# A change to a kernel

A Trainium2 kernel in raw Bass. Each change is traced through the code before it is run; then its result is given, and at the end why.

## The inputs

From the reference program:

~~~python
D_MODEL = 1024
BATCH = 1
SEQ = 512
DEPTH = 2
N_A = DEPTH // 2
N_B = DEPTH - N_A
D_FF = 2816
NORM_EPS = 1e-6
RW_HEAD_DIM = 64
RW_HEADS = D_MODEL // RW_HEAD_DIM
LORA_DECAY = 64
LORA_ICLR = 64
LORA_GATE = 160
RW_GN_EPS = 64e-5
NSA_HEADS = 16
NSA_GROUPS = 4
HEADS_PER_GROUP = NSA_HEADS // NSA_GROUPS
HEAD_DIM = D_MODEL // NSA_HEADS
L_CMP = 32
D_CMP = 16
L_SEL = 64
N_SEL = 16
WINDOW = 512
CMP_HIDDEN = 256
Q_BLK = 32
ROPE_THETA = 10000.0
FORCE_SCORE = 1e6
NEG_INF = -1e30
kernel_name = 'rwkv7_nsa_yoco_macaron'
~~~

The reference program's inputs, by name, type and shape:

~~~text
x: float32 [1, 512, 1024]
norm_ffn1: float32 [2, 1024]
ffn1_w_gate: float32 [2, 1024, 2816]
ffn1_w_up: float32 [2, 1024, 2816]
ffn1_w_down: float32 [2, 2816, 1024]
norm_mix: float32 [2, 1024]
norm_ffn2: float32 [2, 1024]
ffn2_w_gate: float32 [2, 1024, 2816]
ffn2_w_up: float32 [2, 1024, 2816]
ffn2_w_down: float32 [2, 2816, 1024]
rw_mu: float32 [1, 6, 1024]
rw_w_rkv: float32 [1, 3, 1024, 1024]
rw_w0: float32 [1, 1024]
rw_w_lora_a: float32 [1, 1024, 64]
rw_w_lora_b: float32 [1, 64, 1024]
rw_a0: float32 [1, 1024]
rw_a_lora_a: float32 [1, 1024, 64]
rw_a_lora_b: float32 [1, 64, 1024]
rw_g_lora_a: float32 [1, 1024, 160]
rw_g_lora_b: float32 [1, 160, 1024]
rw_k_k: float32 [1, 1024]
rw_k_a: float32 [1, 1024]
rw_r_k: float32 [1, 16, 64]
rw_gn_w: float32 [1, 1024]
rw_gn_b: float32 [1, 1024]
rw_w_o: float32 [1, 1024, 1024]
kv_norm: float32 [1024]
kv_w: float32 [1024, 1536]
kv_k_norm: float32 [3, 64]
cmp_pos_k: float32 [32, 64]
cmp_k_w1: float32 [2048, 256]
cmp_k_w2: float32 [256, 64]
cmp_pos_v: float32 [32, 64]
cmp_v_w1: float32 [2048, 256]
cmp_v_w2: float32 [256, 64]
nsa_w_q: float32 [1, 1024, 1072]
nsa_q_norm: float32 [1, 64]
nsa_w_o: float32 [1, 1024, 1024]
~~~

## The kernel

This version passes the check below. Parts that the changes do not touch are left out, as marked.

~~~python
from contextlib import ExitStack
import numpy as np
import concourse.bass as bass
from concourse import mybir
ALU = mybir.AluOpType
ACT = mybir.ActivationFunctionType
AX = mybir.AxisListType
F32 = mybir.dt.float32
F32R = mybir.dt.float32r
P = 128
T = 512
D = 1024
ND = D // P
# ... lines 14 to 19 left out
def fp(view):
    return view.bitcast(F32)
# ... lines 22 to 61 left out
        def _(sp):
            for sem in s.values():
                sp.sem_clear(sem)
# ... lines 65 to 78 left out
def load_unit(sp, s, core, slot, count, source, cols=None):
# ... lines 80 to 82 left out
def split_unit(dve, s, core, slot, rounds, count, k, m=P, cols=None):
# ... lines 84 to 92 left out
    nc.vector.tensor_tensor(lo, raw, fp(hi), ALU.subtract).then_inc(s["w_ready"], 1)
# ... lines 94 to 107 left out
def sum_squares(core, pool, s, sq="sq", sq_sum="sq_sum"):
    for d in range(ND):
# ... lines 110 to 112 left out
        before = core.sq_sum[:] if d else core.zero[:, 0:1].to_broadcast([P, T])
        core.nc.gpsimd.tensor_tensor(core.sq_sum[:], core.sq[:, d % 2], before, ALU.add).then_inc(s[sq_sum], 1)
    pool.wait_ge(s[sq_sum], ND)
class Norm:
# ... lines 117 to 123 left out
    def scalar(self, act):
        core, s = self.core, self.s
        A = core.nc.scalar.activation
        for d in range(ND):
            A(self.hi[:, d], core.x[:, d], ACT.Copy, scale=self.gain[:, d:d + 1]).then_inc(s["h_hi"], 1)
# ... lines 129 to 131 left out
        A(self.ms[:], self.p_ms[:], ACT.Sqrt, scale=1.0 / D, bias=core.eps[:, 0:1]).then_inc(s["ms"], 1)
    def vector_low(self, dve, tiles):
        for d in tiles:
            dve.wait_ge(self.s["h_hi"], d + 1)
            self.core.nc.vector.scalar_tensor_tensor(out=self.lo[:, d], in0=self.core.x[:, d], scalar=self.gain[:, d:d + 1],
                                                     in1=fp(self.hi[:, d]), op0=ALU.mult, op1=ALU.subtract).then_inc(self.s["h_lo"], 1)
# ... lines 138 to 152 left out
def ffn(core, tag, x_gain, w_gate, w_up, w_down, ahead):
# ... lines 154 to 158 left out
    with ExitStack() as ctx:
        s, sb, ps = open_stage(core, ctx, tag, FFN_SEMS)
        open_ring(core, sb)
        gated = sb("gated", [P, T])
# ... lines 163 to 170 left out
        block = ctx.enter_context(nc.Block())
        @block.sync
        def _(sp):
            unit = 0
            for f0, nf in groups:
                skip = 1 if f0 == 0 else 0
                with sp.Fori(0, nf // 2 - skip) as i:
                    for j in range(4):
                        w = gate if j % 2 == 0 else up
                        src = w[:, :, bass.ds(2 * P * i + (f0 + 2 * skip + j // 2) * P, P)]
                        load_unit(sp, s, core, j, 4 * i + (unit + 4 * skip + j), src)
                unit += 2 * nf
                with sp.Fori(0, ND // 4) as i:
                    for j in range(4):
                        src = down[:, f0:f0 + nf, bass.ds(4 * P * i + j * P, P)]
                        load_unit(sp, s, core, j, 4 * i + (unit + j), src)
                unit += ND
            sp.wait_ge(s["w_ready"], done(unit - 1))
            load_ahead(sp, core, ahead)
        @block.vector
        def _(dve):
# ... lines 192 to 201 left out
            for f0, nf in groups:
# ... lines 203 to 214 left out
                for d in range(ND):
# ... lines 216 to 218 left out
                    nc.vector.scalar_tensor_tensor(out=core.x[:, d], in0=p_down[:, d % 2], scalar=0.5, in1=core.x[:, d],
                                                   op0=ALU.mult, op1=ALU.add).then_inc(s["x_done"], 1)
# ... lines 221 to 270 left out
        def _(act):
            act.sem_inc(s["silu"], 1)
            norm.scalar(act)
            ftile = 0
            for f0, nf in groups:
                with act.Fori(0, nf // 2) as i:
                    for j in range(2):
                        f = 2 * i + (ftile + j)
                        act.wait_ge(s["gate"], f + 1)
                        act.wait_ge(s["act32"], f + 1)
                        nc.scalar.activation(gated[:], gsc[:, j], ACT.Silu).then_inc(s["silu"], 1)
                        act.wait_ge(s["act32"], f + 2)
                        act.sem_inc(s["ready"], 1)
                        nc.scalar.activation(flat(ahi[:, one(2 * i + j)]), act32[:], ACT.Copy).then_inc(s["a_hi"], 1)
                ftile += nf
            square_tiles(core, act, s, ("x_done", 2 + (len(groups) - 1) * ND + 1))
        @block.gpsimd
        def _(pool):
# ... lines 289 to 292 left out
            for f0, nf in groups:
                with pool.Fori(0, nf // 2) as i:
                    for j in range(2):
# ... lines 296 to 299 left out
                        nc.gpsimd.tensor_tensor(act32[:], gated[:], usc[:, j], ALU.mult).then_inc(s["act32"], 1)
                        pool.wait_ge(s["a_hi"], f + 1)
                        pool.sem_inc(s["ready"], 1)
                        nc.gpsimd.tensor_tensor(flat(alo[:, one(2 * i + j)]), act32[:], flat(fp(ahi[:, one(2 * i + j)])),
                                                ALU.subtract).then_inc(s["a_lo"], 1)
# ... lines 305 to 311 left out
def mix_project(core, tag, rkv, lora):
# ... lines 313 to 317 left out
    for name, _, units in PASSES:
# ... lines 319 to 327 left out
    with ExitStack() as ctx:
# ... lines 329 to 339 left out
        block = ctx.enter_context(nc.Block())
# ... lines 341 to 353 left out
        def _(sp):
            for name, _, n in PASSES:
                def load(unit, slot, rounds, e, j):
                    if isinstance(unit, int) and unit < SLOTS:
                        return
                    if name in MAIN:
                        src = wide[MAIN.index(name)][:, :, bass.ds(e * P, P)]
                    else:
                        m = widths[name][j]
                        src = narrow[name].rearrange("(k p) e -> p k e", p=P)[:, :, j * P:j * P + m]
                    load_unit(sp, s, core, slot, unit, src, cols(name, src.shape[2]))
                units_of(sp, name, load, unrolled=True)
            sp.wait_ge(s["w_ready"], done(sum(n for _, _, n in PASSES) - 1))
            load_ahead(sp, core, first_units(ins["rw_w_o"][0]))
        @block.vector
        def _(dve):
# ... lines 370 to 372 left out
            def mix_tile(name, m, slot, d):
# ... lines 374 to 377 left out
                nc.vector.tensor_tensor(dx[slot % 2][:], flat(hd[:, :, 0:T]), flat(hd[:, :, 1:T + 1]),
                                        ALU.subtract).then_inc(s["dx"], 1)
                dve.wait_ge(s["dx"], m + 1)
                dve.wait_ge(s["mix_lo"], m + 1)
                nc.vector.scalar_tensor_tensor(out=mix32[:, slot], in0=dx[slot % 2][:], scalar=mu,
                                               in1=flat(hd[:, :, 1:T + 1]), op0=ALU.mult, op1=ALU.add).then_inc(s["mix32"], 1)
# ... lines 384 to 394 left out
            for name, _, n in PASSES:
                def step(unit, slot, rounds, e, j):
                    m = P if name in MAIN else widths[name][j]
                    if not (isinstance(unit, int) and unit == 0):
                        split_unit(dve, s, core, slot, rounds, unit, ND, m, cols(name, m))
                    for b, other in enumerate(beside.get(name, [])):
                        made = len(beside[name])
                        mix_tile(other, e * made + (began[name] + b), (made * j + b) % 4, e)
                units_of(dve, name, step, unrolled=True)
        @block.scalar
        def _(act):
# ... lines 406 to 408 left out
            nc.scalar.activation(ms[:], p_ms[:], ACT.Sqrt, scale=1.0 / D, bias=core.eps[:, 0:1]).then_inc(s["ms"], 1)
            def round_tile(name, m, slot, d):
                act.wait_ge(s["mix32"], m + 1)
                dst = mhi[:, buf[name], d] if isinstance(d, int) else flat(mhi[:, buf[name], one(d)])
                nc.scalar.activation(dst, mix32[:, slot], ACT.Copy).then_inc(s["mix_hi"], 1)
            for d in range(ND):
                round_tile("r", d, d % 4, d)
            for name, _, n in PASSES:
                def step(unit, slot, rounds, e, j):
# ... lines 418 to 421 left out
                    if name in MAIN:
# ... lines 423 to 425 left out
                        nc.scalar.activation(staged[:, turn], p_out[:, slot], ACT.Copy).then_inc(s["out"], 1)
# ... lines 427 to 429 left out
                    else:
                        m = widths[name][j]
                        act.wait_ge(s["pad"], 1)
                        func = {"lw": ACT.Tanh, "la": ACT.Copy, "lg": ACT.Sigmoid}[name]
                        out = lora["lg"][0:m, j] if name == "lg" else lora["wa"][cols(name, m), 0]
                        nc.scalar.activation(out, p_out[cols(name, m), slot], func).then_inc(s["out"], 1)
                units_of(act, name, step)
# ... lines 437 to 439 left out
        def _(pool):
            pool.sem_inc(s["mix_lo"], 4)
            pool.sem_inc(s["st0"], 16)
            pool.sem_inc(s["st1"], 16)
            def low_tile(name, m, slot, d):
                pool.wait_ge(s["mix_hi"], m + 5)
                if isinstance(d, int):
                    dst, hi = mlo[:, buf[name], d], fp(mhi[:, buf[name], d])
                else:
                    dst, hi = flat(mlo[:, buf[name], one(d)]), flat(fp(mhi[:, buf[name], one(d)]))
                nc.gpsimd.tensor_tensor(dst, mix32[:, slot], hi, ALU.subtract).then_inc(s["mix_lo"], 1)
            for d in range(ND):
                low_tile("r", d, d % 4, d)
            for name in MAIN:
                def step(unit, slot, rounds, e, j):
                    for b, other in enumerate(beside[name]):
                        made = len(beside[name])
                        low_tile(other, e * made + (began[name] + b), (made * j + b) % 4, e)
                units_of(pool, name, step)
        @block.tensor
        def _(pe):
            pe.sem_inc(s["w_free"], SLOTS)
            nc.tensor.matmul(p_ms[:], core.ones[:], core.sq_sum[:], start=True, stop=True).then_inc(s["ms_mm"], 1)
            for name, _, n in PASSES:
                if name in complete:
                    pe.wait_ge(s["mix_lo"], complete[name] + 4)
                def step(unit, slot, rounds, e, j):
                    pe.wait_ge(s["w_ready"], done(unit))
                    pe.wait_ge(s["out"], unit + 1)
                    for k in range(ND):
                        if name == "r" and j == 0:
                            pe.wait_ge(s["mix_lo"], k + 5)
                        mm = three_passes(core, p_out[:, slot], slot, k, mhi[:, buf[name], k], mlo[:, buf[name], k],
                                          k == 0, k == ND - 1)
                    mm.then_inc(s["w_free"], 1)
                units_of(pe, name, step)
    close_stage(core, s)
PAIR_EVENTS = {
# ... lines 478 to 484 stand in the diff
    "chain": 6, "state": 6, "y_mm": 1, "yadd": 1, "cen": 1, "sqy": 1, "dev": 1, "var": 1, "lny": 1, "rs": 1,
    "yn": 2, "gated": 1, "yhi": 1, "pair": 1,
}
C = 64
NC_ = T // C
NT = T // P
KAPPA = float(np.exp(-0.5))
LEVELS = (2, 4, 8, 16, 32)
LN_SCALE = 2.0 ** 16
W0H, A0H, KK, HKA, OKA, RK, GNW, GNB = range(8)
A0, A1, DB, TB, P0, P1, KB, EB = range(8)
def recurrence(core, tag, rkv, lora, yhi, ylo):
    nc, ins = core.nc, core.ins
    with ExitStack() as ctx:
        s, sb, ps = open_stage(core, ctx, tag, list(PAIR_EVENTS) + ["consts", "pv", "zeroed"])
        def at(eng, p, name, k):
            if 0 <= p < ND:
                eng.wait_ge(s[name], p * PAIR_EVENTS[name] + k)
# ... lines 503 to 510 left out
        halves = sb("halves", [P, 1])
        pv = sb("pv", [P, ND, 8])
        r, k, v = row("r"), row("k"), row("v")
        wab, gb = sb("wab", [P, P]), sb("gb", [P, 2, P])
        sg, cum, ce = row("sg"), row("cum"), row("ce")
        cc = cum
        ta = row("ta")
        tw = sg
        ctr, qs = sb("ctr", [P, NC_]), sb("qs", [P, NC_])
        q = [sb(f"q{n}", [P, NC_]) for n in range(4)]
        eex, ep, em = ce, sg, cc
        sqk, kk0, kf, a1 = (row(n) for n in ("sqk", "kk0", "kf", "a1"))
        inv, kp = sqk, kf
        kk, beta = kk0, a1
        rk = core.sq_sum
        bon, gsb = ([row(f"{name}{n}") for n in range(4)] for name in ("bon", "gsb"))
# ... lines 527 to 540 left out
        dev, yn = row("dev"), row("yn")
        bank = ps("bank", [P, 8, T])
        block = ctx.enter_context(nc.Block())
# ... lines 544 to 551 left out
        def parity_banks(banks, span):
            return bank[:, banks, span].rearrange("p b (t c) -> p b t c", c=C)
        quarters = [(b, h) for b in range(2) for h in range(2)]
        def side(h, b):
            return half(b if h == 0 else 1 - b)
        HALF = slice(0, NT * C)
        @block.sync
        def _(sp):
            rows = lambda c, p: rkv[c].rearrange("(e p) t -> e p t", p=P)[p]
# ... lines 561 to 567 stand in the diff
                sp.dma_start(wab[0:C], ins["rw_w_lora_b"][0][:, span]).then_inc(s["wab"], 16)
                sp.dma_start(wab[C:P], ins["rw_a_lora_b"][0][:, span]).then_inc(s["wab"], 16)
                if p == 0:
                    sp.wait_ge(s["zeroed"], 1)
                at(sp, p - 1, "gp", 1)
                sp.dma_start(gb[:, 0], ins["rw_g_lora_b"][0][0:P, span]).then_inc(s["gbl"], 16)
                sp.dma_start(gb[0:32, 1], ins["rw_g_lora_b"][0][P:P + 32, span]).then_inc(s["gbl"], 16)
                at(sp, p - 1, "vturn", 1)
                at(sp, p - 1, "bon", 1)
                sp.dma_start(v[:], rows(2, p)).then_inc(s["lv"], 16)
                at(sp, p - 1, "rk", 1)
                at(sp, p - 1, "tilde", 4)
# ... lines 580 to 586 left out
        def _(pe):
# ... lines 588 to 597 left out
            def gate(p):
                at(pe, p, "gbl", 32)
                at(pe, p, "ta", 1)
# ... lines 601 to 608 left out
            def bonus(p):
                at(pe, p, "rk", 1)
                at(pe, p, "gsb", 1)
                mm(bank[:, P1], core.head_ones[:], rk[:], start=True, stop=True).then_inc(s["bsum"], 1)
            def scores(p):
                A = ar[p % 2]
                at(pe, p, "tilde", 4)
# ... lines 616 to 633 left out
                at(pe, p, "clip", 1)
                at(pe, p, "bon", 1)
# ... lines 636 to 695 left out
            def outer(p):
# ... lines 697 to 716 left out
                at(pe, p + 1, "clip", 1)
                at(pe, p + 1, "bon", 1)
# ... lines 719 to 753 left out
            def step(p):
                ahead = p + 1 < ND
# ... lines 756 to 764 left out
                if ahead:
# ... lines 766 to 771 left out
                if ahead:
# ... lines 773 to 782 left out
                if ahead:
                    values(p + 1)
                product(p, 4)
                if ahead:
# ... lines 787 to 797 left out
            for p in range(ND):
                step(p)
            last = ND - 1
            variance(last - 1)
            for c in range(1, NC_ - 1):
                chain(last, c)
            carried(last, range(1, NC_))
            centered(last)
            variance(last)
        @block.scalar
        def _(act):
            A = nc.scalar.activation
# ... lines 810 to 816 stand in the diff
                at(act, p - 1, "tilde", 4)
                A(tw[:], bank[:, P0], ACT.Tanh, scale=0.5, bias=pv[:, p, W0H:W0H + 1]).then_inc(s["tw"], 1)
                at(act, p, "ap", 1)
# ... lines 820 to 825 stand in the diff
                A(gsb[p % 4][:], bank[:, P1], ACT.Copy).then_inc(s["gsb"], 1)
            def logs(p):
                at(act, p, "clip", 1)
                A(inv[:], sqk[:], ACT.Ln, scale=LN_SCALE).then_inc(s["lnk"], 1)
            def logs_of_output(p):
                if 0 <= p < ND:
                    at(act, p, "var", 1)
                    A(rs, bank[:, EB], ACT.Ln, scale=1.0 / C, bias=core.eps[:, 1:2]).then_inc(s["lny"], 1)
            def roots(p):
                at(act, p, "lnk", 1)
                A(inv[:], inv[:], ACT.Exp, scale=-0.5, bias=half_log[:, 0:1]).then_inc(s["inv"], 1)
            def roots_of_output(p):
                if 0 <= p < ND:
                    at(act, p, "lny", 1)
                    A(rs, rs, ACT.Exp, scale=-0.5).then_inc(s["rs"], 1)
            def decays(p):
                at(act, p, "ce", 1)
                A(eex[:], ce[:], ACT.Exp, scale=-KAPPA).then_inc(s["eex"], 1)
                A(ep[:], cc[:], ACT.Exp, scale=-KAPPA).then_inc(s["ep"], 1)
                A(em[:], cc[:], ACT.Exp, scale=KAPPA).then_inc(s["em"], 1)
                at(act, p, "qsum", 1)
                A(q[p % 4][:], qs[:], ACT.Exp, scale=-KAPPA).then_inc(s["q"], 1)
            def values(p):
                at(act, p, "vturn", 1)
                at(act, p - 2, "within", 1)
                A(line(vtok[p % 2][:]), bank[:, TB], ACT.Copy).then_inc(s["vtok"], 1)
            def turned(p, n):
                at(act, p, "turn", n + 1)
                if n == 0:
                    A(aw[:, :, :, 0], bank[:, TB].rearrange("p (t h c) -> p h t c", t=NT, h=2), ACT.Copy).then_inc(s["tok"], 1)
                else:
                    A(line((btok, ktok)[n - 1][:]), bank[:, TB], ACT.Copy).then_inc(s["tok"], 1)
            def lak_v(p):
                at(act, p, "lakv", 1)
                A(aw[:, :, :, 1], parity_banks(slice(P0, P1 + 1), HALF), ACT.Copy).then_inc(s["aw"], 1)
            def product(p, level):
                at(act, p, "g_mm", level + 1)
                A(blocks[:].rearrange("p h t c -> p h (t c)"), bank[:, A0:A1 + 1, HALF], ACT.Copy).then_inc(s["g"], 1)
            def solved(p):
                at(act, p, "au_mm", 1)
                for h in range(2):
                    A(line(au[h][:]), bank[:, A0 + h], ACT.Copy).then_inc(s["au"], 1)
            def preset(p):
                at(act, p - 1, "au_mm", 1)
                A(factors[:].rearrange("p a h t c -> p (a h t) c"), i64[:].rearrange("p (n c) -> p n c", n=1).to_broadcast([P, 4 * NT, C]),
                  ACT.Copy).then_inc(s["preset"], 1)
            def outer(p):
                at(act, p, "f_mm", 1)
                A(ft[:].rearrange("p (t b) c -> p b t c", b=2), parity_banks(slice(A0, A1 + 1), slice(NT * C, T)), ACT.Copy).then_inc(s["f"], 1)
                at(act, p, "within", 1)
                A(by_parity(ysb), parity_banks(slice(DB, TB + 1), HALF), ACT.Copy).then_inc(s["ysb"], 1)
            def squares(p):
                if 0 <= p < ND:
                    at(act, p, "cen", 1)
                    at(act, p - 1, "yn", 1)
                    A(sqy, bank[:, EB], ACT.Square).then_inc(s["sqy"], 1)
                    A(dev[:], bank[:, EB], ACT.Copy).then_inc(s["dev"], 1)
            def rounded(p):
                if 0 <= p < ND:
                    at(act, p, "gated", 1)
                    A(yhi[:, p], yn[:], ACT.Copy).then_inc(s["yhi"], 1)
            def step(p):
                ahead = p + 1 < ND
                if ahead:
# ... lines 890 to 893 left out
                rounded(p - 3)
                product(p, 1)
                if ahead:
# ... lines 897 to 899 left out
                if ahead:
# ... lines 901 to 905 left out
                if ahead:
# ... lines 907 to 909 left out
                if ahead:
# ... lines 911 to 914 left out
                if ahead:
# ... lines 916 to 918 left out
            act.wait_ge(s["pv"], 2)
# ... lines 920 to 927 left out
            for p in range(ND):
                step(p)
            last = ND - 1
            rounded(last - 2)
            logs_of_output(last - 1)
            roots_of_output(last - 1)
            squares(last)
            rounded(last - 1)
# ... lines 936 to 986 stand in the diff
            TT = V.tensor_tensor
            V.memset(gb[:, 1], 0.0).then_inc(s["zeroed"], 1)
            V.memset(half_log[:], 0.5 * float(np.log(LN_SCALE)))
            V.memset(halves[:], 0.5)
            V.memset(qs[:, NC_ - 1:NC_], 0.0)
            V.memset(resets[:], 1.0).then_inc(s["pv"], 1)
            dve.wait_ge(s["pv"], 1)
            V.memset(resets[:].rearrange("p (c t) -> p c t", t=C)[:, :, 0:1], 0.0)
            for c, name, a in ((W0H, "rw_w0", 0.5), (A0H, "rw_a0", 0.5), (KK, "rw_k_k", 1.0), (HKA, "rw_k_a", 0.5),
                               (RK, "rw_r_k", 1.0), (GNW, "rw_gn_w", 1.0), (GNB, "rw_gn_b", 1.0)):
                V.tensor_scalar(pv[:, :, c], core.vec(name), a, None, ALU.mult)
            V.tensor_scalar(pv[:, :, OKA], core.vec("rw_k_a"), -0.5, 1.0, ALU.mult, ALU.add).then_inc(s["pv"], 1)
            dve.wait_ge(s["pv"], 2)
# ... lines 1000 to 1003 left out
            def key_norm(p):
                at(dve, p, "ssk", 1)
                V.tensor_scalar(sqk[:], bank[:, P0], 1e-24, None, ALU.max).then_inc(s["clip"], 1)
            def sums(p):
                at(dve, p, "sg", 1)
                at(dve, p - 1, "tilde", 4)
                V.tensor_tensor_scan(cum[:], resets[:], sg[:], 0.0, ALU.mult, ALU.add).then_inc(s["cum"], 1)
                at(dve, p, "cum", 1)
                V.tensor_scalar(ctr[:], by_chunk(cum[:])[:, :, C - 1], 0.5, None, ALU.mult).then_inc(s["ctr"], 1)
            def centers(p):
                at(dve, p, "ctr", 1)
                TT(by_chunk(cc[:]), by_chunk(cum[:]), spread(ctr[:]), ALU.subtract).then_inc(s["cc"], 1)
                at(dve, p - 1, "q", 1)
                TT(qs[:, 0:NC_ - 1], ctr[:, 0:NC_ - 1], ctr[:, 1:NC_], ALU.add).then_inc(s["qsum"], 1)
                at(dve, p, "cc", 1)
# ... lines 1019 to 1032 stand in the diff
                TT(ar[p % 2][:, :, 1], tiles(r[:]), tiles(ep[:]), ALU.mult).then_inc(s["tilde"], 1)
            def rows_of_key(p):
                at(dve, p, "em", 1)
                at(dve, p - 1, "turn", 3)
                TT(kt[:], kp[:], em[:], ALU.mult).then_inc(s["tilde"], 1)
                TT(bt[:], beta[:], em[:], ALU.mult).then_inc(s["tilde"], 1)
            def bonus(p):
                at(dve, p, "bsum", 1)
                TT(bon[p % 4][:], bank[:, P1], v[:], ALU.mult).then_inc(s["bon"], 1)
            def scores(p):
                def evict(h):
                    TT(bl[:, h].rearrange("p t a c -> p t (a c)"), tiles(bank[:, A0 + h]), two_masks, ALU.mult).then_inc(s["bl"], 1)
# ... lines 1045 to 1056 left out
            def part(p, level):
                at(dve, p, "bl", 2)
                TT(parts[:, level], bl[:, :, :, 0], merge[:, level].rearrange("p (h t c) -> p h t c", h=1, t=1).to_broadcast([P, 2, NT, C]),
                   ALU.mult).then_inc(s["part"], 1)
            def key_scores(p):
                at(dve, p, "score", 3)
                for h in range(2):
                    TT(kl[:, h].rearrange("p t a c -> p t (a c)"), tiles(bank[:, P0 + h]), two_masks, ALU.mult).then_inc(s["kl"], 1)
            def update(p, level):
                if level < len(LEVELS) - 1:
                    both = factors[:, 0].rearrange("p h t c -> p h (t c)")
                    at(dve, p, "x_mm", level + 1)
                    TT(both, bank[:, A0:A1 + 1, HALF], both, ALU.add).then_inc(s["x"], 1)
                both = factors[:, 1].rearrange("p h t c -> p (h t c)")
                at(dve, p, "xt_mm", level + 1)
                TT(both, bank[:, DB], both, ALU.add).then_inc(s["xt"], 1)
            def outer(p):
                at(dve, p, "f_mm", 1)
                at(dve, p, "f", 1)
                TT(by_parity(rp[:]), parity_banks(slice(A0, A1 + 1), HALF), ar[p % 2][:, :, 1].rearrange("p t (b c) -> p b t c", b=2),
                   ALU.add).then_inc(s["rp"], 1)
                at(dve, p, "z_mm", 1)
                at(dve, p, "q", 1)
                TT(zq[:].rearrange("p (t b) c -> p b t c", b=2), parity_banks(slice(P0, P1 + 1), HALF),
                   q[p % 4][:].rearrange("p (t b a) -> p b t a", b=2, a=1).to_broadcast([P, 2, NT, C]), ALU.mult).then_inc(s["z"], 1)
            def state(p, c):
                if 0 <= p < ND:
# ... lines 1084 to 1086 left out
                    V.scalar_tensor_tensor(out=st[:, c + 1], in0=bank[:, KB, cols(c)], scalar=q[p % 4][:, c:c + 1],
                                           in1=zq[:, c], op0=ALU.mult, op1=ALU.add).then_inc(s["state"], 1)
            def carried(p):
                if 0 <= p < ND:
                    at(dve, p, "ysb", 1)
                    at(dve, p, "y_mm", 1)
                    TT(ysb[:, C:], bank[:, EB, C:], ysb[:, C:], ALU.add).then_inc(s["yadd"], 1)
            def normalized(p):
                if 0 <= p < ND:
                    at(dve, p, "rs", 1)
                    at(dve, p, "dev", 1)
                    at(dve, p - 1, "pair", 1)
                    V.scalar_tensor_tensor(out=yn[:], in0=dev[:], scalar=pv[:, p, GNW:GNW + 1], in1=rs, op0=ALU.mult,
                                           op1=ALU.mult).then_inc(s["yn"], 1)
                    at(dve, p, "yn", 1)
                    V.scalar_tensor_tensor(out=yn[:], in0=yn[:], scalar=pv[:, p, GNB:GNB + 1], in1=bon[p % 4][:], op0=ALU.add,
                                           op1=ALU.add).then_inc(s["yn"], 1)
            def step(p):
                ahead = p + 1 < ND
                scores(p)
# ... lines 1107 to 1112 stand in the diff
                state(p - 1, 2)
                update(p, 1)
                state(p - 1, 3)
                part(p, 3)
# ... lines 1117 to 1122 stand in the diff
                    key_norm(p + 1)
                state(p - 1, 6)
                if ahead:
                    centers(p + 1)
                update(p, 3)
                part(p, 4)
                carried(p - 1)
# ... lines 1130 to 1136 stand in the diff
                    bonus(p + 1)
                    rows_of_key(p + 1)
                outer(p)
# ... lines 1140 to 1157 stand in the diff
    nc = core.nc
    w = weights.rearrange("(k p) e -> p k e", p=P)
    with ExitStack() as ctx:
        s, sb, ps = open_stage(core, ctx, tag, ADD_SEMS)
        open_ring(core, sb)
        p_out = ps("p_out", [P, 2, T])
        block = ctx.enter_context(nc.Block())
        @block.sync
        def _(sp):
            for u in range(SLOTS, ND):
                load_unit(sp, s, core, u % 4, u, w[:, :, u * P:(u + 1) * P])
            sp.wait_ge(s["w_ready"], done(ND - 1))
            load_ahead(sp, core, ahead)
        @block.vector
        def _(dve):
            dve.sem_inc(s["w_ready"], SLOTS)
            dve.sem_inc(s["x_done"], 2)
            for u in range(4):
                split_unit(dve, s, core, u, 0, u, ND)
            for u in range(ND):
                dve.wait_ge(s["w_free"], done(u))
                nc.vector.tensor_tensor(core.x[:, u], core.x[:, u], p_out[:, u % 2], ALU.add).then_inc(s["x_done"], 1)
                if u < ND - 4:
                    split_unit(dve, s, core, u % 4, u // 4 + 1, u + 4, ND)
        @block.tensor
        def _(pe):
            pe.sem_inc(s["w_free"], SLOTS)
            for i in range(ND // 4):
                for j in range(4):
                    pe.wait_ge(s["w_ready"], done(4 * i + j))
                    pe.wait_ge(s["x_done"], 4 * i + (j + 1))
                    for k in range(ND):
                        mm = three_passes(core, p_out[:, j % 2], j, k, yhi[:, k], ylo[:, k], k == 0, k == ND - 1)
                    mm.then_inc(s["w_free"], 1)
        @block.scalar
        def _(act):
            square_tiles(core, act, s, ("x_done", 3))
        @block.gpsimd
        def _(pool):
            sum_squares(core, pool, s)
    close_stage(core, s)
G = 4
KIND = G * C
# ... lines 1201 to 1206 left out
class HeadProjection:
    def __init__(self, core, s, sb, ps, x_gain, weights, units, gains, scale):
        nc = core.nc
        self.core, self.s, self.w, self.units, self.gains, self.scale = core, s, weights.rearrange("(k p) e -> p k e", p=P), units, gains, scale
# ... lines 1211 to 1235 left out
        at = 0
        for u, (kind, m, _, _) in enumerate(self.units):
# ... lines 1238 to 1243 left out
    def vector(self, dve):
        core, s, V = self.core, self.s, self.core.nc.vector
        U = len(self.units)
# ... lines 1247 to 1253 left out
        V.tensor_scalar(self.gain[:], self.gain[:], self.scale, None, ALU.mult).then_inc(s["scaled"], 1)
        self.norm.vector_rstd(dve)
        dve.wait_ge(s["scaled"], 1)
        for u in range(U + 3):
            if self.is_kind(u - 3, "rotate"):
# ... lines 1259 to 1263 left out
                V.tensor_tensor(self.rot[:, r], self.t1[:, r % 2], self.t2[:, r % 2], ALU.add).then_inc(s["rot"], 1)
# ... lines 1265 to 1280 left out
    def tensor(self, pe):
        core, s, T_ = self.core, self.s, self.core.nc.tensor
        U = len(self.units)
# ... lines 1284 to 1321 left out
    def scalar(self, act):
        core, s, A = self.core, self.s, self.core.nc.scalar.activation
        U = len(self.units)
        self.norm.scalar(act)
        for u in range(U + 4):
# ... lines 1327 to 1336 left out
            if self.is_kind(u - 1, "rotate"):
# ... lines 1338 to 1341 left out
                A(self.rs[:, r % 2], self.p_ss[:], ACT.Ln, scale=1.0 / C, bias=core.eps[:, 0:1]).then_inc(s["ln"], 1)
                act.wait_ge(s["ln"], r + 1)
                A(self.rs[:, r % 2], self.rs[:, r % 2], ACT.Exp, scale=-0.5).then_inc(s["rs"], 1)
            if self.is_kind(u - 2, "turn"):
                r = self.index(u - 2)
                act.wait_ge(s["turned"], r + 1)
                A(self.tok[:, r], self.p_swap[:], ACT.Copy).then_inc(s["copied"], 1)
# ... lines 1349 to 1368 left out
def queries(core, tag, gain, weights, q_gain, q_rot, q_plain, gate_logits, ahead):
# ... lines 1370 to 1372 left out
    with ExitStack() as ctx:
        s, sb, ps = open_stage(core, ctx, tag, HEADS_SEMS)
        heads = HeadProjection(core, s, sb, ps, gain, weights, units, [q_gain], C ** -0.5)
        block = ctx.enter_context(nc.Block())
        @block.sync
        def _(sp):
            heads.sync(sp)
            sp.wait_ge(s["w_ready"], done(len(units) - 1))
            load_ahead(sp, core, ahead)
        @block.vector
        def _(dve):
            heads.vector(dve)
        @block.tensor
        def _(pe):
            heads.tensor(pe)
        @block.scalar
        def _(act):
            heads.scalar(act)
            heads.finish(act)
        @block.gpsimd
        def _(pool):
            heads.gpsimd(pool)
    close_stage(core, s)
def shared_kv(core, kv, k_rot, v_tok, k_cmp, v_cmp, ahead):
# ... lines 1397 to 1407 left out
    with ExitStack() as ctx:
# ... lines 1409 to 1413 left out
        NB = G * N_CMP
        tok = [fp(t[:])[:, 0:G] for t in (heads.norm.hi, heads.norm.lo)]
# ... lines 1416 to 1424 left out
        block = ctx.enter_context(nc.Block())
        @block.sync
        def _(sp):
# ... lines 1428 to 1441 left out
            load_ahead(sp, core, ahead)
# ... lines 1443 to 1448 left out
        def _(act):
            heads.scalar(act)
            for which in range(2):
                act.wait_ge(s["h1"], NL * which + NL)
                for t in range(NH):
                    nc.scalar.activation(hid[:, which, t], p_h[:, 2 * which + t, 0:NB], ACT.Gelu_apprx_tanh).then_inc(s["gelu"], 1)
            act.wait_ge(s["c2"], 1)
            nc.scalar.activation(sqc[:], p_o[0:C, 0:NB], ACT.Square).then_inc(s["sqc"], 1)
            act.wait_ge(s["c2"], 2)
            nc.scalar.activation(vc[:], p_h[0:NB, 2, 0:C], ACT.Copy).then_inc(s["vc"], 1)
            act.wait_ge(s["c_ss"], 1)
            nc.scalar.activation(rsc[:], p_ss[0:C, 0:NB], ACT.Ln, scale=1.0 / C, bias=core.eps[0:C, 0:1]).then_inc(s["c_ln"], 1)
            act.wait_ge(s["c_ln"], 1)
            nc.scalar.activation(rsc[:], rsc[:], ACT.Exp, scale=-0.5).then_inc(s["c_rs"], 1)
            heads.finish(act)
# ... lines 1464 to 1492 left out
        def _(dve):
            heads.vector(dve)
            dve.wait_ge(s["pos_turned"], 1)
            nc.vector.tensor_copy(pos[:], p_o[:, 0:2 * NL].rearrange("p (a l) -> p a l", a=2)).then_inc(s["pos_copied"], 1)
            dve.wait_ge(s["pos_copied"], 1)
            dve.wait_ge(s["tok"], 64)
            for n, (which, lp) in enumerate(steps):
                if n >= 4:
                    dve.wait_ge(s["h1"], n - 3)
                src = tok[which][:, :, 2 * lp:2 * lp + CMP_STRIDE * (N_CMP - 1) + 1:CMP_STRIDE]
                nc.vector.tensor_scalar(blk[:, n % 4].rearrange("p (g n) -> p g n", g=G), src,
                                        pos[:, which, lp:lp + 1], None, ALU.add).then_inc(s["blk"], 1)
            dve.wait_ge(s["c_gain"], 16)
            dve.wait_ge(s["c_rs"], 1)
            nc.vector.scalar_tensor_tensor(out=kc[:], in0=p_o[0:C, 0:NB], scalar=c_gain[:, 0:1], in1=rsc[:],
                                           op0=ALU.mult, op1=ALU.mult).then_inc(s["kc"], 1)
        @block.gpsimd
        def _(pool):
            heads.gpsimd(pool)
    close_stage(core, s)
def attention_steps():
    steps, turn = [], None
    for group in range(2):
        for pair in range(2):
# ... lines 1517 to 1524 left out
STEPS = attention_steps()
# ... lines 1526 to 1533 left out
def attention(core, tag, q_plain, q_rot, gate_logits, k_rot, v_tok, k_cmp, v_cmp, yhi, ylo):
    nc, ins = core.nc, core.ins
    U = len(STEPS)
    assert U % 4 == 0
    per_body = {e: sum(st[0] in kinds for st in STEPS) for e, kinds in ATTENTION_EVENTS.items()}
    with ExitStack() as ctx:
        s, sb, ps = open_stage(core, ctx, tag, list(ATTENTION_EVENTS) + ["in0", "in1", "cmp_in0", "cmp_in1", "v_in0", "v_in1", "gl", "consts", "sig", "gt", "gates", "ready",
                                               "split", "rounded"])
        def at(eng, i, name, u):
            kinds = ATTENTION_EVENTS[name]
            whole, u = divmod(u, U)
            count = sum(st[0] in kinds for st in STEPS[:u + 1]) + whole * per_body[name]
            eng.wait_ge(s[name], i * per_body[name] + (per_body[name] + count))
# ... lines 1547 to 1549 left out
        kk = [sb(f"kk{g}", [P, 2, T]) for g in range(2)]
# ... lines 1551 to 1571 left out
        block = ctx.enter_context(nc.Block())
        @block.sync
        def _(sp):
# ... lines 1575 to 1577 left out
            for i in range(2):
                for g in range(2):
                    last = max(u for u, st in enumerate(STEPS) if st[0] != "turn" and st[1] == g)
                    at(sp, i, "o_mm", last - U)
                    it = lambda view: view[one(i)].rearrange
                    keys = k_rot.rearrange("(b e x d) t -> x e d b t", b=2, x=2, d=C)[g][one(i)].rearrange("o d b t -> (o d) b t")
# ... lines 1584 to 1588 left out
                    for h in range(2):
                        sp.dma_start(kk[g][C * h:C * h + C], keys).then_inc(s[f"in{g}"], 16)
# ... lines 1591 to 1599 left out
        def _(pe):
# ... lines 1601 to 1606 left out
            def scores(i, u):
                kind, g, pair, head, t = STEPS[u]
# ... lines 1609 to 1621 left out
                if t == 0:
                    pe.wait_ge(s["split"], 10 * i + (5 * g + 2 * pair + head + 2))
# ... lines 1624 to 1629 left out
            def turn(i, u):
                kind, g, pair, head, t = STEPS[u]
                at(pe, i, "copied_v", u - 1)
                at(pe, i, "copied_a", u - 1)
                if kind == "turn":
                    last = max(w for w in range(U) if STEPS[w] == ("main", g, pair, 1, NT - 1))
# ... lines 1636 to 1650 left out
            def weigh(i, u):
                kind, g, pair, head, t = STEPS[u]
# ... lines 1653 to 1682 left out
        def _(act):
# ... lines 1684 to 1687 left out
            def exps(i, u):
                kind, g, pair, head, t = STEPS[u]
# ... lines 1690 to 1693 left out
                if kind == "cmp":
                    at(act, i, "nmax", u)
                    for t in range(NT):
                        a = A(probs[:, slot, 0, t * N_CMP:(t + 1) * N_CMP], masked[:, slot, t], ACT.Exp,
                              bias=nmax[:, slot, t:t + 1], accum_out=sums[:, u % 4, t:t + 1])
# ... lines 1699 to 1707 left out
            def copy(i, u):
                kind, g, pair, head, t = STEPS[u]
                at(act, i, "turned", u)
                at(act, i, "o_mm", u - 2)
                if kind == "turn":
                    A(flat(yhi[:, one(4 * i + (2 * g + pair))]), bank[:, 4], ACT.Copy).then_inc(s["copied_a"], 1)
                elif kind == "cmp":
                    A(pt[0:N_CMP, u % 2, 0], bank[0:N_CMP, 4], ACT.Copy).then_inc(s["copied_a"], 1)
                else:
                    n = (t + 1) * P
                    A(pt[:, u % 2, 1, 0:n], bank[:, 5, 0:n], ACT.Copy).then_inc(s["copied_a"], 1)
# ... lines 1719 to 1724 left out
        def split_group(eng, unit, n):
# ... lines 1726 to 1729 left out
            unit.tensor_copy(khi[g][:], kk[g][:]).then_inc(s["rounded"], 1)
            eng.wait_ge(s["rounded"], 5 * n + 1)
            unit.tensor_tensor(klo[g][:], kk[g][:], fp(khi[g][:]), ALU.subtract).then_inc(s["split"], 1)
            for h in range(4):
                eng.wait_ge(s["split"], 5 * n + h + 1)
                unit.tensor_copy(q2[g][:, h], qr[g][:, h]).then_inc(s["rounded"], 1)
                eng.wait_ge(s["rounded"], 5 * n + h + 2)
                unit.tensor_tensor(q2[g][C:P, h], qr[g][C:P, h], fp(q2[g][C:P, h]), ALU.subtract).then_inc(s["split"], 1)
        @block.gpsimd
        def _(pool):
            for n in range(1, 4):
                split_group(pool, nc.gpsimd, n)
        @block.vector
        def _(dve):
            V = nc.vector
# ... lines 1745 to 1754 left out
            def maxima(i, u):
                kind, g, pair, head, t = STEPS[u]
# ... lines 1757 to 1760 left out
                if kind == "cmp":
                    V.tensor_tensor(masked[:, slot], bank[:, 2 * slot, 0:NT * N_CMP].rearrange("p (t n) -> p t n", t=NT),
                                    cmp_neg[:], ALU.add).then_inc(s["masked"], 1)
# ... lines 1764 to 1769 left out
            def copy(i, u):
                kind, g, pair, head, t = STEPS[u]
# ... lines 1772 to 1780 left out
            def reciprocals(i, u):
                kind, g, pair, head, t = STEPS[u]
# ... lines 1783 to 1786 left out
            def coefficients(i, u):
                kind, g, pair, head, t = STEPS[u]
# ... lines 1789 to 1794 left out
            def combine(i, u):
                kind, g, pair, head, t = STEPS[u]
# ... lines 1797 to 1837 left out
        block = ctx.enter_context(nc.Block())
        @block.sync
        def _(sp):
            sp.dma_start(core.ident[:], core.consts["c_ident"]).then_inc(s["const"], 16)
            sp.dma_start(core.head_ones[:], core.consts["c_head_ones"]).then_inc(s["const"], 16)
            for name in VECTORS:
                n = int(np.prod(ins[name].shape)) // P
                r = core.row[name]
                shape = ins[name].shape
                src = ins[name]
                axes = " ".join("abcd"[:len(shape)])
                src = src.rearrange(f"{axes} -> ({axes})") if len(shape) > 1 else src
                src = src.rearrange("(r p) -> r p", p=P)
                for tile in range(2):
                    lo, hi = max(r, tile * P), min(r + n, tile * P + P)
                    if lo < hi:
                        sp.dma_start(rows[lo - tile * P:hi - tile * P, tile], src[lo - r:hi - r]).then_inc(s["rows"], 16)
            load_ahead(sp, core, ahead)
            core.row_loads = sum(1 + (core.row[v] < P < core.row[v] + int(np.prod(ins[v].shape)) // P) for v in VECTORS)
        @block.scalar
        def _(act):
            for t in range(nt):
                act.dma_start(tok[:, t], ins["x"].rearrange("b (t p) d -> t p (b d)", p=P)[t]).then_inc(s["x"], 16)
            for d in range(ND):
                act.wait_ge(s["turned"], d + 1)
                nc.scalar.activation(core.x[:, d], turn[:, d % 4], ACT.Copy).then_inc(s["copied"], 1)
            for tile, n in enumerate((P, rest)):
                act.wait_ge(s["turned"], ND + tile + 1)
                nc.scalar.activation(core.vecs[:, tile * P:tile * P + n], turn[:, tile, 0:n], ACT.Copy).then_inc(s["copied"], 1)
        @block.vector
        def _(dve):
            nc.vector.memset(core.ones[:], 1.0)
            nc.vector.memset(core.eps[:, 0:1], EPS)
            nc.vector.memset(core.eps[:, 1:2], GN_EPS)
            nc.vector.memset(core.zero[:], 0.0).then_inc(s["filled"], 1)
        @block.tensor
        def _(pe):
            pe.wait_ge(s["const"], 32)
            pe.wait_ge(s["x"], 16 * nt)
            for d in range(ND):
                if d >= 4:
                    pe.wait_ge(s["copied"], d - 3)
                for t in range(nt):
                    mm = nc.tensor.transpose(turn[:, d % 4, t * P:(t + 1) * P], tok[:, t, d * P:(d + 1) * P], core.ident[:])
                mm.then_inc(s["turned"], 1)
            pe.wait_ge(s["rows"], 16 * core.row_loads)
            for tile, n in enumerate((P, rest)):
                pe.wait_ge(s["copied"], ND - 3 + tile)
                nc.tensor.transpose(turn[:, tile, 0:n], rows[0:n, tile], core.ident[0:n, 0:n]).then_inc(s["turned"], 1)
# ... lines 1887 to 1894 left out
        block = ctx.enter_context(nc.Block())
        steps = [(t, q) for t in range(nt) for q in range(2)]
        @block.tensor
        def _(pe):
            for n, (t, q) in enumerate(steps):
                if n >= 4:
                    pe.wait_ge(s["copied"], n - 3)
                for j in range(4):
                    mm = nc.tensor.transpose(turn[:, n % 4, j * P:(j + 1) * P],
                                             core.x[:, 4 * q + j, t * P:(t + 1) * P], core.ident[:])
                mm.then_inc(s["turned"], 1)
        @block.scalar
        def _(act):
            for n, (t, q) in enumerate(steps):
                act.wait_ge(s["turned"], n + 1)
                nc.scalar.activation(tok[:, t, q * T:(q + 1) * T], turn[:, n % 4], ACT.Copy).then_inc(s["copied"], 1)
        @block.sync
        def _(sp):
            dst = out.rearrange("b (t p) d -> t p (b d)", p=P)
            for t in range(nt):
                sp.wait_ge(s["copied"], 2 * t + 2)
                sp.dma_start(dst[t], tok[:, t]).then_inc(s["out"], 16)
            sp.wait_ge(s["out"], 16 * nt)
def program(nc, ins, consts, out):
    with ExitStack() as ctx:
# ... lines 1920 to 1927 left out
        with ExitStack() as mixing:
            hold = lambda name, shape, dt=F32: mixing.enter_context(nc.sbuf_tensor(name, shape, dt))
            lora = {n: hold(f"lora_{n}", [P, c, T]) for n, c in (("wa", 1), ("lg", 2))}
            mix_project(core, "mix", rkv, lora)
            yhi, ylo = hold("y_hi", [P, ND, T], F32R), hold("y_lo", [P, ND, T], F32R)
# ... lines 1933 to 1940 left out
        with ExitStack() as mixing:
            hold = lambda name, shape, dt=F32: mixing.enter_context(nc.sbuf_tensor(name, shape, dt))
# ... lines 1943 to 1945 left out
            yhi, ylo = hold("o_hi", [P, ND, T], F32R), hold("o_lo", [P, ND, T], F32R)
# ... lines 1947 to 1993 left out
~~~

## The check

Each version is built for the chip and then run in the instruction-level simulator with its race detector on. The run must end, and the outputs must be finite and agree with the reference within bounds. A version can fail by a data race, a semaphore race, a deadlock, NaN or inf, wrong values, a read of memory that it has not written, or a refusal by the build. The simulator fills memory that was never written with NaN and refuses most reads of bytes that still belong to an earlier tile. The race detector takes semaphore waits and drains, with what follows from them, as order. Queue order serves between TensorE's matmuls and transposes, except in the row-tile case below; on another engine it does not order a compute instruction's write after an earlier compute instruction's read, whatever the distance. It also counts as data races, when nothing orders them, two engines on one PSUM bank and 32-partition quadrant, reads included; two matmuls from different row tiles of one tiling mode into one bank and quadrant; and two Pool instructions in which different Q7 cores both read or both write the same 16 partitions, the cores being counted from each operand's start partition. A wait on an engine's compute instruction covers its earlier compute instructions. Most reads of SBUF or PSUM bytes last written under another tensor's name are refused, padding included.

## Change 1, to the kernel above

~~~diff
--- before.py
+++ after.py
@@ -478,7 +478,7 @@
     "lk": 16, "lr": 16, "lv": 16, "wab": 32, "gbl": 32,
     "zp": 1, "ap": 1, "ssk": 1, "gp": 1, "vturn": 1, "bsum": 1,
     "sqk": 1, "tw": 1, "sg": 1, "ta": 1, "gsb": 1, "lnk": 1, "inv": 1, "eex": 1, "ep": 1, "em": 1, "q": 1, "vtok": 1,
-    "pk": 6, "clip": 1, "cum": 1, "ctr": 1, "cc": 1, "ce": 1, "qsum": 1, "rk": 1, "tilde": 4, "bon": 1,
+    "pka": 3, "pkv": 3, "clip": 1, "cum": 1, "ctr": 1, "cc": 1, "ce": 1, "qsum": 1, "rk": 1, "tilde": 4, "bon": 1,
     "score": 3, "bl": 2, "kl": 2, "xin": 4, "part": 5, "turn": 3, "tok": 3, "lakv": 1, "aw": 1,
     "g_mm": 5, "g": 5, "x_mm": 4, "x": 4, "xt_mm": 5, "xt": 5, "au_mm": 1, "au": 2, "preset": 1,
     "rp_mm": 1, "rp": 1, "f_mm": 1, "f": 1, "z_mm": 1, "z": 1, "within": 1, "ysb": 1,
@@ -561,7 +561,8 @@
             def load(p):
                 span = slice(p * P, p * P + P)
                 at(sp, p - 1, "sqk", 1)
-                at(sp, p - 1, "pk", 4)
+                at(sp, p - 1, "pka", 1)
+                at(sp, p - 1, "pkv", 1)
                 sp.dma_start(k[:], rows(1, p)).then_inc(s["lk"], 16)
                 at(sp, p - 1, "zp", 1)
                 at(sp, p - 1, "ap", 1)
@@ -810,7 +811,9 @@
             line = lambda view: view.rearrange("p t c -> p (t c)")
             def key_square(p):
                 at(act, p, "lk", 16)
-                at(act, p - 1, "pk", 5)
+                at(act, p - 1, "pkv", 2)
+                at(act, p - 1, "tilde", 4)
+                A(kk0[:], k[:], ACT.Copy, scale=pv[:, p, KK:KK + 1]).then_inc(s["pka"], 1)
                 A(sqk[:], k[:], ACT.Square, scale=pv[:, p, KK:KK + 1]).then_inc(s["sqk"], 1)
             def rates(p):
                 at(act, p, "zp", 1)
@@ -820,6 +823,9 @@
                 A(ta[:], bank[:, P1], ACT.Tanh, scale=0.5, bias=pv[:, p, A0H:A0H + 1]).then_inc(s["ta"], 1)
                 at(act, p, "tw", 1)
                 A(sg[:], tw[:], ACT.Identity, scale=0.5, bias=halves[:, 0:1]).then_inc(s["sg"], 1)
+                at(act, p, "ta", 1)
+                A(kf[:], ta[:], ACT.Identity, scale=pv[:, p, HKA:HKA + 1], bias=pv[:, p, OKA:OKA + 1]).then_inc(s["pka"], 1)
+                A(a1[:], ta[:], ACT.Identity, scale=0.5, bias=halves[:, 0:1]).then_inc(s["pka"], 1)
             def gate(p):
                 at(act, p, "gp", 1)
                 at(act, p - 4, "gated", 1)
@@ -936,51 +942,6 @@
             logs_of_output(last)
             roots_of_output(last)
             rounded(last)
-        @block.gpsimd
-        def _(pool):
-            G = nc.gpsimd
-            def keys(p):
-                at(pool, p, "lk", 16)
-                at(pool, p - 1, "tilde", 4)
-                G.tensor_scalar(kk0[:], k[:], pv[:, p, KK:KK + 1], None, ALU.mult).then_inc(s["pk"], 1)
-                at(pool, p, "ta", 1)
-                G.tensor_scalar(kf[:], ta[:], pv[:, p, HKA:HKA + 1], pv[:, p, OKA:OKA + 1], ALU.mult, ALU.add).then_inc(s["pk"], 1)
-                G.tensor_scalar(a1[:], ta[:], 0.5, 0.5, ALU.mult, ALU.add).then_inc(s["pk"], 1)
-                at(pool, p, "pk", 2)
-                G.tensor_tensor(kp[:], k[:], kf[:], ALU.mult).then_inc(s["pk"], 1)
-            def rate_keys(p):
-                at(pool, p, "pk", 3)
-                at(pool, p, "inv", 1)
-                G.tensor_tensor(kk[:], kk0[:], inv[:], ALU.mult).then_inc(s["pk"], 1)
-                at(pool, p, "pk", 5)
-                G.tensor_tensor(beta[:], kk[:], a1[:], ALU.mult).then_inc(s["pk"], 1)
-            def gated(p):
-                if 0 <= p < ND:
-                    at(pool, p, "yn", 2)
-                    G.tensor_tensor(yn[:], yn[:], gsb[p % 4][:], ALU.mult).then_inc(s["gated"], 1)
-            def rounded(p):
-                if 0 <= p < ND:
-                    at(pool, p, "yhi", 1)
-                    G.tensor_tensor(ylo[:, p], yn[:], fp(yhi[:, p]), ALU.subtract).then_inc(s["pair"], 1)
-            def step(p):
-                ahead = p + 1 < ND
-                rounded(p - 3)
-                if ahead:
-                    keys(p + 1)
-                    rate_keys(p + 1)
-                gated(p - 2)
-            pool.wait_ge(s["pv"], 2)
-            keys(0)
-            rate_keys(0)
-            for p in range(ND):
-                step(p)
-            last = ND - 1
-            rounded(last - 2)
-            gated(last - 1)
-            rounded(last - 1)
-            gated(last)
-            rounded(last)
-            pool.wait_ge(s["pair"], ND)
         @block.vector
         def _(dve):
             V = nc.vector
@@ -1019,14 +980,31 @@
                 TT(ce[:], cc[:], sg[:], ALU.subtract).then_inc(s["ce"], 1)
             def bonus_terms(p):
                 at(dve, p, "lr", 16)
-                at(dve, p, "pk", 4)
+                at(dve, p, "pkv", 1)
                 at(dve, p - 1, "bsum", 1)
                 V.scalar_tensor_tensor(out=rk[:], in0=r[:], scalar=pv[:, p, RK:RK + 1], in1=kp[:], op0=ALU.mult,
                                        op1=ALU.mult).then_inc(s["rk"], 1)
+            def keys(p):
+                at(dve, p, "pka", 2)
+                TT(kp[:], k[:], kf[:], ALU.mult).then_inc(s["pkv"], 1)
+            def rate_keys(p):
+                at(dve, p, "pka", 3)
+                at(dve, p, "inv", 1)
+                TT(kk[:], kk0[:], inv[:], ALU.mult).then_inc(s["pkv"], 1)
+                at(dve, p, "pkv", 2)
+                TT(beta[:], kk[:], a1[:], ALU.mult).then_inc(s["pkv"], 1)
+            def gated(p):
+                if 0 <= p < ND:
+                    at(dve, p, "yn", 2)
+                    TT(yn[:], yn[:], gsb[p % 4][:], ALU.mult).then_inc(s["gated"], 1)
+            def rounded(p):
+                if 0 <= p < ND:
+                    at(dve, p, "yhi", 1)
+                    TT(ylo[:, p], yn[:], fp(yhi[:, p]), ALU.subtract).then_inc(s["pair"], 1)
             def rows_of_query(p):
                 at(dve, p, "eex", 1)
                 at(dve, p, "ep", 1)
-                at(dve, p, "pk", 6)
+                at(dve, p, "pkv", 3)
                 at(dve, p - 2, "rp", 1)
                 V.scalar_tensor_tensor(out=ar[p % 2][:, :, 0], in0=tiles(kk[:]), scalar=-1.0, in1=tiles(eex[:]), op0=ALU.mult,
                                        op1=ALU.mult).then_inc(s["tilde"], 1)
@@ -1107,6 +1085,7 @@
                 part(p, 0)
                 key_scores(p)
                 part(p, 1)
+                rounded(p - 3)
                 update(p, 0)
                 state(p - 1, 1)
                 part(p, 2)
@@ -1117,6 +1096,7 @@
                 state(p - 1, 4)
                 if ahead:
                     sums(p + 1)
+                    keys(p + 1)
                 update(p, 2)
                 state(p - 1, 5)
                 if ahead:
@@ -1130,7 +1110,9 @@
                 if ahead:
                     bonus_terms(p + 1)
                 normalized(p - 2)
+                gated(p - 2)
                 if ahead:
+                    rate_keys(p + 1)
                     rows_of_query(p + 1)
                 update(p, 4)
                 if ahead:
@@ -1140,18 +1122,25 @@
             key_norm(0)
             sums(0)
             centers(0)
+            keys(0)
             bonus_terms(0)
+            rate_keys(0)
             rows_of_query(0)
             rows_of_key(0)
             bonus(0)
             for p in range(ND):
                 step(p)
             last = ND - 1
+            rounded(last - 2)
             normalized(last - 1)
+            gated(last - 1)
             for c in range(1, NC_ - 1):
                 state(last, c)
+            rounded(last - 1)
             carried(last)
             normalized(last)
+            gated(last)
+            rounded(last)
     close_stage(core, s)
 ADD_SEMS = ["raw0", "raw1", "raw2", "raw3", "w_free", "w_hi", "w_ready", "x_done", "sq", "sq_sum"]
 def project_add(core, tag, yhi, ylo, weights, ahead):
~~~

### Trace

1. Hunks in order.
 - Table: `"pk": 6` becomes `"pka": 3` and `"pkv": 3`.
 - SP `load`: its wait on `pk` 4 becomes waits on `pka` 1 and `pkv` 1 of p-1.
 - ACT `key_square`: waits on `pkv` 2 and `tilde` 4 of p-1, and writes `kk0` from `k`.
 - ACT `rates`: writes `kf` and `a1` from `ta`.
 - The whole Pool block goes, `pool.wait_ge(s["pair"], ND)` included.
 - DVE gains `keys`, `rate_keys`, `gated` and `rounded`; `bonus_terms` and `rows_of_query` wait on `pkv`.
 - DVE `step` gains four calls, the prologue two, the tail five.

2. Counts. In pair p, ACT raises `pka` for `kk0`, `kf`, `a1`: three. DVE raises `pkv` for `kp`, `kk`, `beta`: three. For p=0 `keys` waits on `pka` 2 and `rate_keys` on 3; for p=7 the values are 23 and 24. The totals agree with the table, and each semaphore has one raising engine. The relative order of `key_square` and `rates` in ACT's `step` is in left-out lines.

3. Are the ACT operands legal? `ACT.Identity, scale=pv[...], bias=pv[...]` takes [P,1] pointers, and the Trainium skill's page "ScalarE: Activation LUTs" gives scale and bias as immediates or per-partition pointers. `halves` and `pv` come from DVE before `pv` reaches 2, and `act.wait_ge(s["pv"], 2)` precedes use. Legal and written.

4. Do the aliases survive? `inv, kp = sqk, kf` and `kk, beta = kk0, a1`. ACT overwrites `kk0`, `kf` and `a1` of p only after `tilde` 4 of p-1, the last of DVE's reads of `kk`, `kp` and `beta`; DVE's `rk` read comes earlier on that queue. ACT overwrites `sqk` after `pkv` 2 of p-1, the reader of `inv`. ACT's own reads of `ta` in p-1 come before its next write of `ta`: `tilde` 4 follows `pkv` 3, which follows `pka` 3, so a chain of waits covers it. No race appears here.

5. Is `k` replaced too early? Its readers are ACT's `kk0` (`pka` 1), ACT's square (`sqk` 1) and DVE's `kp` (`pkv` 1). `load` waits on all three for p-1, so the reload is ordered.

6. `yn` on DVE. `normalized(p)` waits on `pair` of p-1, `gated` on `yn` 2, ACT `rounded` on `gated`, and DVE `rounded` on `yhi`. The data are well ordered. What remains is whether the in-order queues can serve these waits, since `rounded` and `gated` used to sit on a queue of their own.

7. Steady state, p=4. DVE runs `rounded(1)` after `part(4, 1)` and waits for `yhi` 2. ACT runs `rounded(1)` before `product(4, 1)`, and it needs `gated` of 1, which DVE issued in step 3. The ACT lines ahead of it in step 4 are partly left out, so a tie to `update(4, 0)` cannot be excluded, nor is one shown. `gated(2)` waits only on DVE's own `yn`. `rate_keys(5)` comes after `key_norm(5)` and `centers(5)`, and `rows_of_query(5)` depended on `inv` at that place already.

8. Tail on DVE, last=7, in issue order: `rounded(5)`, `normalized(6)`, `gated(6)`, `state(7, 1)` to `state(7, 6)`, `rounded(6)`, `carried(7)`, `normalized(7)`, `gated(7)`, `rounded(7)`.
 Tail on ACT: `rounded(5)`, `logs_of_output(6)`, `roots_of_output(6)`, `squares(7)`, `rounded(6)`, and then the last logs, roots and `rounded(7)`.
 The last DVE step issued `gated(5)`, so `rounded(5)` is served: ACT makes `yhi` 6 and DVE continues. `normalized(6)` needs `rs` 7 from `roots_of_output(6)`, which precedes `squares(7)` on ACT. Served as well.

9. Does `rounded(6)` on DVE get served? It waits `at(dve, 6, "yhi", 1)`, that is `yhi` ≥ 7. The only source is ACT's `rounded(6)`, which stands behind `squares(7)`. `squares(7)` begins with `at(act, p, "cen", 1)`, that is `cen` ≥ 8. `cen` of pair 7 comes from PE's `centered(last)`, called after `carried(last, range(1, NC_))`.
 What does `centered(7)` need? Its body is left out. The printed lines show DVE's `carried` doing `TT(ysb[:, C:], bank[:, EB, C:], ysb[:, C:], ALU.add)` with `yadd`, which completes y, while ACT's `squares` reads the centred result out of the same `bank[:, EB]`. The centring matmul must therefore follow `yadd` of 7, both for the value of `ysb` and for the bank it overwrites.
 `yadd` of 7 is raised by DVE's `carried(7)`, which stands behind `rounded(6)` on DVE.

10. The ring closes: DVE `rounded(6)` waits for `yhi` 7; ACT `rounded(6)` stands behind `squares(7)`; `squares(7)` waits for `cen` 8; PE `centered(7)` waits for `yadd` 8; DVE `carried(7)` stands behind `rounded(6)`. The skill's page "PSUM — Partial Sum Buffer" gives the ScalarE and VectorE queues as strict FIFO, so neither engine can pass its blocked instruction. Before the change `rounded(6)` sat on Pool, and DVE went from `state(7, 6)` straight to `carried(7)`, so the ring was open.
 Could `pair` or `yhi` be met otherwise? `yhi` counts one per pair, and before that point ACT has raised it only for pairs 0 to 5, so it holds 6. It stays there.

11. Removed final wait on `pair`: the last `ylo` write now has no printed waiter, and `close_stage` is left out. This lies after the ring and cannot be met first.

12. Weighing. The aliasing, counts and operands hold. The tail cycle between DVE, ACT and PE does not depend on timing, and it is reached at the end of the recurrence, before any output exists. The one inferred link, `centered` after `yadd`, is forced by the data. The forecast is a hang in the recurrence tail, with DVE stopped on `yhi` ≥ 7.

Verdict before the run: it deadlocks (chance of passing: 4 in 100).

### Result

The version deadlocked.

~~~text
DeadlockException: Deadlock detected!
simulate(): machine quiescent with 10 timeline(s) still parked — deadlock:
  Core 0: DVE waits for ACT, ACT waits for PE, PE waits for DVE.
  The program has branches, so an instruction said to be still to come may never run.
  Core 0: DVE is stuck at I-9833 (TensorTensor, kernel.py:1003): yhi_rec (Sem227) is 6 and must be >= 7. ACT I-8956 (Activation, kernel.py:892) would add 1, but comes 3 instructions after I-8952, where ACT is stuck; 1 more instruction would add to it.
  Core 0: ACT is stuck at I-8952 (EventSemaphore, just before kernel.py:887): cen_rec (Sem219) is 7 and must be >= 8. PE I-8422 (Matmult, kernel.py:754) would add 1, but PE is stuck at it.
  Core 0: PE is stuck at I-8422 (Matmult, kernel.py:754): yadd_rec (Sem218) is 7 and must be >= 8. DVE I-9836 (TensorTensor, kernel.py:1071) would add 1, but comes 2 instructions after I-9833, where DVE is stuck.
  Core 0: PL is stuck at I-9860 (EventSemaphore): barrier_Pool_Activation_PE_DVE_SP_gather (Sem96) is 1 and must be >= 4. SP I-9949 (Drain, just before kernel.py:82) would add 1, but comes 80 instructions after I-9858, where SP is stuck; 74 more instructions would add to it.
  Core 0: SP is stuck at I-9858 (EventSemaphore, just before kernel.py:64): barrier_Pool_Activation_PE_DVE_SP_release (Sem97) is 0 and must be >= 1. PL I-9861 (EventSemaphore) would add 4, but comes 1 instruction after I-9860, where PL is stuck; 18 more instructions would ad
~~~

## Trying a fix

Step 10's ring: DVE holds `yhi_rec` at 6 of 7, ACT `cen_rec` at 7 of 8, PE `yadd_rec` at 7 of 8. `carried(last)` must precede `rounded(last - 1)`, which must stay before `normalized(last)`. Step 11's lost final `pair` wait is restored on DVE.

~~~diff
--- before.py
+++ after.py
@@ -1137,9 +1137,10 @@
             for c in range(1, NC_ - 1):
                 state(last, c)
+            carried(last)
             rounded(last - 1)
-            carried(last)
             normalized(last)
             gated(last)
             rounded(last)
+            dve.wait_ge(s["pair"], ND)
     close_stage(core, s)
 ADD_SEMS = ["raw0", "raw1", "raw2", "raw3", "w_free", "w_hi", "w_ready", "x_done", "sq", "sq_sum"]
~~~

`yadd` 8 can now be raised before DVE waits for `yhi` 7, so PE, then ACT, can move on; `normalized(last)` still finds `pair` 7 behind it. The last wait counts eight `pair` increments, one per pair, all issued ahead of it. The remaining risk is a race that the deadlock hid, in the moved key work or in left-out lines; the aliases and waits printed speak against one. Chance of passing: 88 in 100.

The patched version passed the check.

The run confirms the reordering: the ring is gone and nothing else failed in the check; the patched version was not run on a chip. The patch cures the fault and keeps all the moved work on ACT and DVE. In the tail, `rounded(last - 1)` gives up its place ahead of `carried(last)`. The closing `pair` wait is extra order that the message did not ask for.

## Why change 1 failed

The deciding rule is in the skill's page "PSUM — Partial Sum Buffer": the ScalarE and VectorE queues are strict FIFO, so a blocked wait holds back everything behind it. Before the change, `rounded(last - 1)` sat on Pool's queue, and DVE reached `carried(last)` without it.

A chip would hang as well (not run): the semaphore waits are the kernel's own and the in-order queues are the engines', not a rule of the checker.

The trace in hindsight. Step 9 decided it, by asking which instruction serves `rounded(6)` on DVE; step 10 closed the ring, and its counts agree with the message. The body of PE's `centered` is left out; step 9 inferred its wait on `yadd` from the data, and the message confirms that wait. Step 7 rested on left-out ACT lines, and the run got past that place into the tail. Step 11's doubt: the failing run stopped before that point, and the patched version has the `pair` wait again.

To carry over. When work moves from its own engine's queue onto one that other engines also wait for, follow each moved wait to the instruction that raises it, in the prologue, the loop and especially the tail, and check that nothing on that path stands behind the wait itself.
